# A change to a kernel

A Trainium2 kernel in raw Bass. Each change is traced through the code before it is run; then its result is given, and at the end why.

## The inputs

From the reference program:

~~~python
D_MODEL = 1024
BATCH = 1
SEQ = 256
DEPTH = 2
CTX_LEN = 256
GRID_W = 64
ROPE_BASE = 10000.0
EPS = 1e-6
Q_BLOCK = 128
MLA_HEADS = 8
MLA_Q_RANK = 256
MLA_KV_RANK = 128
MLA_NOPE = 64
MLA_ROPE = 32
MLA_V = 64
MLA_QK = MLA_NOPE + MLA_ROPE
CONV_CH = 512
CONV_W = 31
GQA_HEADS = 8
GQA_KV_HEADS = 2
GQA_HD = 64
N_BRANCH = 3
IN_SIZES = (MLA_Q_RANK, MLA_KV_RANK, MLA_ROPE, 2 * CONV_CH, GQA_HEADS * GQA_HD, GQA_KV_HEADS * GQA_HD, GQA_KV_HEADS * GQA_HD, N_BRANCH * D_MODEL)
D_IN = MLA_Q_RANK + MLA_KV_RANK + MLA_ROPE + 2 * CONV_CH + GQA_HEADS * GQA_HD + 2 * GQA_KV_HEADS * GQA_HD + N_BRANCH * D_MODEL
N_EXPERTS = 16
N_GROUPS = 4
EXPERTS_PER_GROUP = N_EXPERTS // N_GROUPS
TOP_K = 2
D_EXPERT = 512
kernel_name = "hybrid_mla_conformer_gqa_moe_dit"
_drawn_inputs = setup_inputs
def setup_inputs(seed: int = 0) -> dict:
    key = jax.random.key(seed)
    ks = jax.random.split(key, 32)
    cnt = [0]
    def nrm(shape, scale):
        k = ks[cnt[0]]
        cnt[0] += 1
        return scale * jax.random.normal(k, shape, jnp.float32)
    def gain(shape):
        return 1.0 + nrm(shape, 0.02)
    L, D, E, F = DEPTH, D_MODEL, N_EXPERTS, D_EXPERT
    return {
        'x': nrm((BATCH, SEQ, D), 1.0),
        'c': nrm((BATCH, D), 1.0),
        'ctx': nrm((BATCH, CTX_LEN, D), 1.0),
        'c_ctx': nrm((D,), 1.0),
        'w_mod': nrm((L, D, 6 * D), 0.5 * D ** -0.5),
        'b_mod': nrm((L, 6 * D), 0.02),
        'norm1_g': gain((L, D)),
        'norm2_g': gain((L, D)),
        'w_in': nrm((L, D, D_IN), D ** -0.5),
        'mla_q_norm': gain((L, MLA_Q_RANK)),
        'mla_kv_norm': gain((L, MLA_KV_RANK)),
        'mla_w_uq': nrm((L, MLA_Q_RANK, MLA_HEADS * MLA_QK), MLA_Q_RANK ** -0.5),
        'mla_w_ukv': nrm((L, MLA_KV_RANK, MLA_HEADS * (MLA_NOPE + MLA_V)), MLA_KV_RANK ** -0.5),
        'mla_q_gain': gain((L, MLA_QK)),
        'mla_k_gain': gain((L, MLA_QK)),
        'mla_w_o': nrm((L, MLA_HEADS * MLA_V, D), (MLA_HEADS * MLA_V) ** -0.5),
        'conv_w': nrm((L, CONV_W, CONV_CH), CONV_W ** -0.5),
        'conv_b': nrm((L, CONV_CH), 0.02),
        'conv_ln_g': gain((L, CONV_CH)),
        'conv_ln_b': nrm((L, CONV_CH), 0.02),
        'conv_w_o': nrm((L, CONV_CH, D), CONV_CH ** -0.5),
        'gqa_q_gain': gain((L, GQA_HD)),
        'gqa_k_gain': gain((L, GQA_HD)),
        'gqa_w_o': nrm((L, GQA_HEADS * GQA_HD, D), (GQA_HEADS * GQA_HD) ** -0.5),
        'w_out': nrm((L, D, D), D ** -0.5),
        'router_w': nrm((D, E), D ** -0.5),
        'router_bias': nrm((E,), 0.01),
        'moe_w_gate': nrm((L, E, D, F), D ** -0.5),
        'moe_w_up': nrm((L, E, D, F), D ** -0.5),
        'moe_w_down': nrm((L, E, F, D), F ** -0.5),
    }
def setup_inputs(seed=0):
    import zlib
    import numpy as np
    out = dict(_drawn_inputs(seed))
    spreads = {}
    factors = {'norm1_g': 8.0,
     'mla_q_norm': 8.0,
     'mla_kv_norm': 4.573,
     'mla_q_gain': 8.0,
     'mla_k_gain': 8.0,
     'conv_b': 10.697,
     'conv_ln_g': 3.034,
     'conv_ln_b': 4.478,
     'gqa_q_gain': 8.0,
     'gqa_k_gain': 8.0}
    for name, (base, spread) in spreads.items():
        noise = np.random.default_rng([zlib.crc32(name.encode()), seed]).standard_normal(out[name].shape)
        drawn = base * np.exp(spread * noise) if base else spread * noise
        out[name] = __import__('jax').numpy.asarray(drawn.astype(out[name].dtype))
    for name, factor in factors.items():
        out[name] = (out[name] * factor).astype(out[name].dtype)
    return out
~~~

## The kernel

This version passes the check below. Parts that the changes do not touch are left out, as marked.

~~~python
from contextlib import ExitStack
import concourse.bass as bass
from concourse import mybir
P = 128
D, SEQ, CTX, DEPTH = 1024, 256, 256, 2
LT, CT = SEQ // P, CTX // P
NT = LT + CT
KC = D // P
D_MOD = 6 * D
QR, KVR, ROPE, NOPE, VD, H = 256, 128, 32, 64, 64, 8
QK = NOPE + ROPE
CC, CW = 512, 31
GH, GKV, GD = 8, 2, 64
NE, NG, EG, F = 16, 4, 4, 512
GRID_W = 64
EPS = 1e-6
HALF = 512
COL_CQ, COL_CONV, COL_GQ = 0, QR + KVR + ROPE, QR + KVR + ROPE + 2 * CC
COL_GK = COL_GQ + GH * GD
COL_GATE = COL_GK + 2 * GKV * GD
D_IN = COL_GATE + 3 * D
W_CQKV = QR + KVR + ROPE
# ... lines 23 to 29 stand in the diff
U32 = mybir.dt.uint32
ALU = mybir.AluOpType
ACT = mybir.ActivationFunctionType
AX = mybir.AxisListType.X
C_ID, C_ROPE = 0, 128
ROPEW = 2 * (2 * 8) + 2 * (2 * 16)
C_ALL = C_ROPE + LT * ROPEW
# ... lines 37 to 69 left out
def backbone(nc, a, consts, out):
    with ExitStack() as ctx:
        sem = lambda n: ctx.enter_context(nc.semaphore(n))
        ps = [ctx.enter_context(nc.psum_tensor(f"bank{i}", [P, HALF], F32)) for i in range(8)]
        base = (nc.sbuf_base + 63) // 64 * 64
        def sb(name, at, shape, dt=F32):
            return nc.alloc_sbuf_tensor_at(name, [P, *shape], dt, offset=base + 4 * at)
# ... lines 77 to 79 left out
        ypad = sb("ypad", o + 2048, [4, 2, PADW])
        cv = sb("cv", o + 2048 + 8 * PADW, [4, 2, SEQ])
        q_tm = sb("q_tm", o, [NT, H, QK])
        kfull = sb("kfull", o + 3072, [NT, H, QK])
        o += 2048 + 8 * PADW + 2048
# ... lines 85 to 87 left out
        x_sb = sb("x_sb", o, [NT, D]); o += 4096
        hT = sb("hT", o, [KC, NT * P]); o += 4096
        rowA = sb("rowA", o, [2, D])
        rowB = sb("rowB", o + 2048, [2, D])
        merged = sb("merged", o, [NT, D]); o += 4096
        m0 = o
        cqkv = sb("cqkv", o, [NT, W_CQKV])
        normg = sb("normg", o, [D]); o += 4 * W_CQKV
# ... lines 96 to 100 left out
        rowG = sb("rowG", o, [2, D]); o += 2048
        headT = sb("headT", o, [2, 2, NT * P])
        htile = sb("htile", o, [2, D]); o += 2048
# ... lines 104 to 106 left out
        junk = sb("junk", o, [D]); o += 2048
# ... lines 108 to 111 left out
        def small(name, shape):
            nonlocal o
            t = sb(name, o, shape)
            n = 1
            for d in shape:
                n *= d
            o += (n + 7) // 8 * 8
            return t
        cst = small("cst", [C_ALL])
        qkg = small("qkg", [2 * QK + 2 * GD + NE])
        colg = small("colg", [3])
        crows = small("crows", [CC])
        convc = small("convc", [4, CW + 3])
        sT = small("sT", [2 * KC])
        ssum = small("ssum", [3, NT])
        wk = small("wk", [2, NT])
        rw = small("rw", [KC, NE])
        rowY = sb("rowY", o, [2, NT], U32)
        rowL = sb("rowL", o + 8, [2, NT], U32)
        toku = sb("toku", o + 16, [NT], U32)
        ni = sb("ni", o + 24, [32], I32)
        cur = sb("cur", o + 56, [2, 8], U32)
        o += 72
        rinv = small("rinv", [4])
# ... lines 136 to 142 stand in the diff
        assert base + 4 * o <= nc.sbuf_usable_end, (base + 4 * o - nc.sbuf_usable_end)
        e = m0 + 4 * W_CQKV
        xg = sb("xg", e, [2, D]); e += 2048
        yg = sb("yg", e, [2, D]); e += 2048
        xgT = sb("xgT", e, [2, KC, P]); e += 2048
        sg = sb("sg", e, [2, F]); e += 1024
        hh = sb("hh", e, [2, F]); e += 1024
        hhT = sb("hhT", e, [2, 4, P]); e += 1024
        r1 = sb("r1", e, [32, NT * NE]); e += 2048
        mods = sb("mods", m0 + 4 * W_CQKV + 1024, [D_MOD])
# ... lines 153 to 158 stand in the diff
        bnst = sb("bnst", m0 + 4 * W_CQKV + 1024 + 2048 + 2048 + 144, [NT, 8])
        mv = sb("mv", m0 + 4 * W_CQKV + 1024 + 2048 + 2048 + 176, [NT, 2])
        mod_d = nc.dram_tensor("mod_d", [2, DEPTH * D_MOD], F32, kind="Internal").ap()
        list_d = [nc.dram_tensor(f"list_d{l}", [P * LISTW, 1], U32, kind="Internal").ap() for l in range(DEPTH)]
        h2_d = [nc.dram_tensor(f"h2_d{l}", [(NT, LT)[l] * P, D], F32, kind="Internal").ap() for l in range(DEPTH)]
        y_d = [nc.dram_tensor(f"y_d{l}", [ITEMS * P, D], F32, kind="Internal").ap() for l in range(DEPTH)]
        ident = cst[:, C_ID:C_ID + P]
        bank = Banks([sem(f"bank_full{i}") for i in range(8)], [sem(f"bank_read{i}") for i in range(8)])
        s_cst, s_c, s_x, s_zero, s_out = sem("s_cst"), sem("s_c"), sem("s_x"), sem("s_zero"), sem("s_out")
        slab_in = [sem(f"slab_in{i}") for i in range(4)]
        mod_in = [sem(f"mod_in{i}") for i in range(4)]
        mod_full, mod_read = sem("mod_full"), sem("mod_read")
        mod_out = [sem(f"mod_out{i}") for i in range(MODG)]
        s_bias = sem("s_bias")
        s_silu_c, s_zset = sem("s_silu_c"), sem("s_zset")
        dve_step, act_step = sem("dve_step"), sem("act_step")
        names = ["pad", "sq", "sqm", "sqrt", "rows1", "rows2", "rows3", "rows4", "par", "h", "csq", "cn", "st", "nrm",
                 "nmax", "cvd", "lnv", "lns", "mg", "xm", "h2", "h2o", "rcst", "mask", "ni", "xf", "scat"]
        S = [{n: sem(f"{n}{l}") for n in names} for l in range(DEPTH)]
        mnames = ["gu", "sig", "h", "xt", "xtA", "xtD", "ht", "htA", "y", "yA", "yD", "cur"]
        M = [{n: sem(f"moe_{n}{l}") for n in mnames} for l in range(DEPTH)]
# ... lines 180 to 186 stand in the diff
            T = QT[l] - 1
            def win(c0, w):
                return [(w_cols(a["w_in"][l], c0, w), w)]
            def gates(b):
                for hf in range(2):
                    yield f"g{b}{hf}", win(COL_GATE + b * D + hf * HALF, HALF), (l, "g", b, hf, T)
            def branch(b):
                w = a[("mla_w_o", "conv_w_o", "gqa_w_o")[b]]
                yield f"o{b}", [(w[l].rearrange("(k p) n -> p k n", p=P), None)], (l, "o", b, 1, T)
            yield "b1", win(COL_CONV, CC), (l, "b1", T)
            yield "b2", win(COL_CONV + CC, CC), (l, "b2", T)
            yield "b0", win(COL_CQ, W_CQKV), (l, "b0", NT - 1)
            yield "b4", win(COL_GK, 2 * GKV * GD), (l, "b4", NT - 1)
            yield "b3", win(COL_GQ, GH * GD), (l, "b3", T)
            yield from gates(1)
            yield "up", None, (l, "ukv", NT - 1, 1)
            yield from branch(1)
            for b in MERGE:
                yield from branch(b)
                yield from gates(b)
            for hf in range(2):
                yield f"w{hf}", [(w_cols(a["w_out"][l], hf * HALF, HALF), HALF)], (l, "w", hf, T)
# ... lines 209 to 211 left out
        for l in range(DEPTH):
# ... lines 213 to 225 left out
        def plan_layer(l):
# ... lines 227 to 264 left out
            for kind in ("gqa", "mla"):
                for i, step in attn_order(l, kind):
# ... lines 267 to 270 left out
                    else:
                        bank.plan((l, kind, step, i), {"s": (2, 3), "pT": (4, 5), "pv": (6, 7)}[step])
# ... lines 273 to 290 left out
            if l + 1 < DEPTH:
                for j in range(MODB):
                    bank.plan((l, "mod", j), (2, 3, 6, 7))
        def par_count(l):
            return 16 * (11 if l == 0 else 10)
# ... lines 296 to 310 stand in the diff
            src = w.rearrange("o (k p) n -> p (o k) n", p=P)
            dst = slab[slot][:] if kind < 2 else slab[slot][:].rearrange("p (k j) n -> p k (j n)", k=4)
            sp.dma_start(dst, src).then_inc(m_in[l][slot], 16)
        def store_item(sp, l, m, u, item):
            sp.wait_ge(m["yA"], item + 2)
            sp.wait_ge(m["yD"], item + 2)
            sp.dma_start(y_d[l][bass.ds(item * P, P), :], yg[:, u, :]).then_inc(m_yo[l][u], 16)
        block = ctx.enter_context(nc.Block())
        @block.sync
        def _(sp):
            sp.dma_start(cst[:], consts[:, 0:C_ALL]).then_inc(s_cst, 16)
            sp.dma_start(crow[0:KC, :], a["c"].rearrange("o (k p) -> (o k) p", p=P)).then_inc(s_c, 16)
            sp.dma_start(crow[KC:2 * KC, :], a["c_ctx"].rearrange("(k p) -> k p", p=P)).then_inc(s_c, 16)
            w_v = a["w_mod"][0].rearrange("(k p) n -> p k n", p=P)
            with sp.Fori(0, MODG) as i:
                for u in range(4):
                    sp.wait_ge(mod_read, 4 * i + (u + 1))
                    sp.dma_start(slab[u][:], w_v[:, :, bass.ds((4 * i + u) * HALF, HALF)]).then_inc(mod_in[u], 16)
            for l in range(DEPTH):
                mine = [q for q in slab_plan if q[0] == l]
# ... lines 331 to 336 stand in the diff
                        flat = slab[slot][:].rearrange("p k n -> p (k n)")
                        uq = a["mla_w_uq"][l].rearrange("(k p) n -> p k n", p=P)
                        sp.dma_start(flat[:, 0:2 * H * QK].rearrange("p (k n) -> p k n", k=2), uq).then_inc(slab_in[slot], 16)
                        sp.dma_start(flat[:, 2 * H * QK:2 * H * QK + H * (NOPE + VD)], a["mla_w_ukv"][l]).then_inc(slab_in[slot], 16)
                        continue
                    ap, w = src[0]
                    if w is None:
                        dst = slab[slot][:].rearrange("p (k j) n -> p k (j n)", k=4)
                    else:
                        dst = slab[slot][:, :, 0:w]
                    sp.dma_start(dst, ap).then_inc(slab_in[slot], 16)
                m = M[l]
                def load_item(u, e):
                    for kind, w in enumerate(("moe_w_gate", "moe_w_up", "moe_w_down")):
                        yield kind, MSLOT[3 * u + kind], a[w][l][e]
                slot_last = {1: mine[13][5], 2: mine[14][5], 3: mine[15][5], 0: mine[16][5], 4: mine[12][5], 5: mine[12][5]}
                for u in range(2):
                    for kind, slot, w in load_item(u, slice(u, u + 1)):
                        bank.wait_full(sp, slot_last[slot])
                        load_expert(sp, l, slot, kind, w)
                        if (u, kind) == (0, 1) and l + 1 < DEPTH:
                            w_v = a["w_mod"][l + 1].rearrange("(k p) n -> p k n", p=P)
                            for j in range(MODB):
                                at = MODSLOT[j % 4]
                                bank.wait_full(sp, slot_last[at])
                                sp.dma_start(slab[at][:], w_v[:, :, j * HALF:(j + 1) * HALF]).then_inc(mod_in[at], 16)
                                slot_last[at] = (l, "mod", j)
                sp.wait_ge(S[l]["ni"], 1)
                pairs = sp.value_load(ni[0:1, ITEMS:ITEMS + 1], min_val=NE // 2, max_val=ITEMS // 2)
                with sp.Fori(1, pairs) as q:
                    for u in range(2):
                        e = sp.value_load(ni[0:1, bass.ds(2 * q + u, 1)], min_val=0, max_val=NE - 1)
                        for kind, slot, w in load_item(u, bass.ds(e, 1)):
                            if kind < 2:
                                sp.wait_ge(m["gu"], 4 * q + (2 * u - 4 + kind + 1))
                            else:
                                sp.wait_ge(m["y"], 4 * q + (2 * u - 4 + 2))
                            load_expert(sp, l, slot, kind, w)
                        store_item(sp, l, m, u, 2 * q + (u - 2))
                for u in range(2):
                    store_item(sp, l, m, u, 2 * pairs + (u - 2))
        @block.tensor
        def _(pe):
# ... lines 380 to 385 left out
            def pb(key):
                return ps[bank.at[key][0]]
            pe.wait_ge(s_cst, 16)
            pe.wait_ge(s_c, 32)
            pe.transpose(ps[7][:, 0:2 * KC], crow[0:2 * KC, :], ident[0:2 * KC, 0:2 * KC]).then_inc(mod_full, 1)
            pe.wait_ge(s_silu_c, 2)
            with pe.Fori(0, MODG) as i:
                for u in range(4):
# ... lines 394 to 397 left out
                    mm.then_inc(mod_full, 1)
# ... lines 399 to 409 left out
            for l in range(DEPTH):
# ... lines 411 to 481 left out
                U = attn_units(l)
                for kind in ("gqa", "mla"):
                    pe.wait_ge(s["nrm"], 1 if kind == "gqa" else 2)
                    d = QK if kind == "mla" else GD
                    kslot = (lambda h: h % 2) if kind == "mla" else (lambda h: h // 4)
                    for i, step in attn_order(l, kind):
# ... lines 488 to 507 left out
                        else:
                            bank.wait_read(pe, (l, kind, "pT", i))
# ... lines 510 to 513 left out
                    for i in range(len(U)):
                        if i >= len(U) - 2:
                            bank.wait_read(pe, (l, kind, "pv", i))
# ... lines 517 to 551 left out
                pe.wait_ge(s_zero, ZEROED)
# ... lines 553 to 573 left out
                G, UP, X0, X1, HT_, Y0, Y1 = (ps[i] for i in (2, 3, 4, 5, 6, 7, 0))
                def gather_T(item, u):
                    pe.wait_ge(m_xg[l][u], item)
                    for hf, X in enumerate((X0, X1)):
                        for c in range(4):
                            mm = pe.transpose(X[:, c * P:(c + 1) * P], xg[:, u, (4 * hf + c) * P:(4 * hf + c + 1) * P], ident)
                        mm.then_inc(m["xt"], 1)
# ... lines 581 to 585 left out
                for j in range(MODB - 4, MODB) if l + 1 < DEPTH else ():
                    bank.wait_read(pe, (l, "mod", j))
                pe.wait_ge(s["ni"], 1)
                pairs = pe.value_load(ni[0:1, ITEMS:ITEMS + 1], min_val=NE // 2, max_val=ITEMS // 2)
                gather_T(16, 0)
                with pe.Fori(0, pairs) as q:
                    for u in range(2):
# ... lines 593 to 596 left out
                        for slot, B, free in ((sg_, G, "sig"), (su_, UP, "h")):
                            pe.wait_ge(m_in[l][slot], 16 * q + 16)
                            pe.wait_ge(m[free], done)
                            for k in range(KC):
                                mm = pe.matmul(B[:], xgT[:, u, k, :], slab[slot][:, k, :], start=k == 0, stop=k == KC - 1)
# ... lines 602 to 617 left out
        def _(act):
            steps = [0]
            def step(ins):
                ins.then_inc(act_step, 1)
                steps[0] += 1
                act.wait_ge(act_step, steps[0])
            def copy_of(key, dst, src):
                bank.wait_full(act, key)
# ... lines 626 to 635 stand in the diff
            for l in range(DEPTH):
                T, s, m = QT[l], S[l], M[l]
                def square(n, t):
                    if n:
                        act.wait_ge(s["sq"], n)
                    act.activation(junk[:], x_sb[:, t, :], ACT.Square, accum_out=ssum[:, 0, t:t + 1]).then_inc(s["sq"], 1)
                def root(n, t):
                    act.wait_ge(s["sqm"], n + 1)
                    act.activation(ssum[:, 2, t:t + 1], ssum[:, 1, t:t + 1], ACT.Sqrt).then_inc(s["sqrt"], 1)
# ... lines 645 to 648 left out
                def conv_input_gates():
                    for t in range(T):
                        key = (l, "b2", t)
                        bank.wait_full(act, key)
                        if t >= 2:
                            bank.wait_read(act, (l, "b1", t - 2))
                        bank.read(act.activation(sgt[:, t % 2, :], pb(key)[:], ACT.Sigmoid), key)
                if l == 0:
# ... lines 657 to 667 stand in the diff
                    for g in range(MODG):
                        act.wait_ge(mod_out[g], 16)
                else:
                    for t in range(NT):
                        act.wait_ge(S[l - 1]["xf"], t + 1)
                        square(t, t)
                        root(t, t)
# ... lines 675 to 681 left out
                for c in range(4):
                    key = (l, "yT", c)
                    copy_of(key, ypad[:, c, 0:T // LT, CW // 2:CW // 2 + SEQ], pb(key)[:, 0:T * P].rearrange("p (s n) -> p s n", n=SEQ))
# ... lines 685 to 687 left out
                for t in range(NT):
                    bank.wait_read(act, (l, "b0", t))
                    if t < T:
                        act.activation(junk[:, 0:QR], cqkv[:, t, 0:QR], ACT.Square, accum_out=cstat[:, t, 0:1])
                    ins = act.activation(junk[:, QR:QR + KVR], cqkv[:, t, QR:QR + KVR], ACT.Square, accum_out=cstat[:, t, 1:2])
# ... lines 693 to 701 left out
                def conv_gate(hf):
                    for t in range(T):
                        key = (l, "g", 1, hf, t)
                        bank.wait_full(act, key)
                        bank.read(act.activation(merged[:, t, hf * HALF:(hf + 1) * HALF], pb(key)[:], ACT.Sigmoid), key)
                conv_gate(0)
                for c in range(3):
# ... lines 709 to 711 left out
                    bank.read(act.activation(cT[:, c, 0:n], pb(key)[:, 0:n], ACT.Identity, scale=colg[:, c:c + 1]), key)
# ... lines 713 to 715 left out
                for c in range(4):
                    key = (l, "zT", c)
                    bank.wait_full(act, key)
                    bank.read(act.activation(zT[:, c, 0:T * P], pb(key)[:, 0:T * P], ACT.Silu, scale=convc[:, c, CW + 1:CW + 2],
                                             bias=convc[:, c, CW + 2:CW + 3]), key)
# ... lines 721 to 735 left out
                U = attn_units(l)
                for kind in ("gqa", "mla"):
                    d = QK if kind == "mla" else GD
                    kslot = (lambda h: h % 2) if kind == "mla" else (lambda h: h // 4)
                    scale = float(d) ** -0.5
                    for i, stage in attn_order(l, kind):
# ... lines 742 to 747 left out
                        h, t = U[i]
                        n = keys_of[t][1] - keys_of[t][0]
                        if stage == "s":
                            act.wait_ge(s["nmax"], (len(U) if kind == "mla" else 0) + i + 1)
                            bank.wait_full(act, key)
# ... lines 753 to 759 stand in the diff
                            copy_of(key, probT[:, i % 2, 0:n, :], pb(key)[:, 0:n * P].rearrange("p (j q) -> p j q", q=P))
                    for c in range(4):
                        key = (l, kind, "oT", c)
                        dst = oT_mla if kind == "mla" else oT_gqa
                        copy_of(key, dst[:, c, 0:T * P], pb(key)[:, 0:T * P])
                i, used = 0, []
                for b in MERGE:
                    for hf in range(2):
                        for t in range(T):
# ... lines 769 to 773 left out
                            bank.read(act.activation(sgt[:, i % 2, :], pb(key)[:], ACT.Sigmoid), key)
# ... lines 775 to 779 left out
                stored = []
                def h2_store(t):
                    if t not in stored:
                        stored.append(t)
                        act.wait_ge(s["h2"], t + 1)
                        act.dma_start(h2_d[l][t * P:(t + 1) * P, :], htile[:, t % 2, :]).then_inc(s["h2o"], 16)
                for t in range(T):
# ... lines 787 to 792 left out
                    root(NT + t, t)
# ... lines 794 to 798 left out
                bank.read(act.activation(r1[:, R_S, 0:T * NE], pb(key)[:, 0:T * NE], ACT.Sigmoid), key)
                if l + 1 < DEPTH:
# ... lines 801 to 806 left out
                X0, HT_, Y0 = ps[4], ps[6], ps[7]
                for name in ("sig", "htA", "yA"):
                    act.sem_inc(m[name], 1)
                for u in range(2):
                    act.sem_inc(m_yo[l][u], 16)
                act.wait_ge(s["ni"], 1)
                pairs = act.value_load(ni[0:1, ITEMS:ITEMS + 1], min_val=NE // 2, max_val=ITEMS // 2)
                act.wait_ge(m["xt"], 1)
                act.activation(xgT[:, 0, 0:4, :], X0[:].rearrange("p (c n) -> p c n", c=4), ACT.Copy).then_inc(m["xtA"], 1)
                with act.Fori(0, pairs) as q:
                    for u in range(2):
# ... lines 818 to 820 left out
                        act.activation(sg[:, u, :], ps[2][:], ACT.Silu).then_inc(m["sig"], 1)
                        act.wait_ge(m["xt"], 4 * q + (2 * u + 3))
# ... lines 823 to 826 left out
                        act.wait_ge(m_yo[l][u], 16 * q + 16)
                        act.activation(yg[:, u, 0:HALF], Y0[:], ACT.Copy).then_inc(m["yA"], 1)
            for t in range(LT):
                act.wait_ge(S[DEPTH - 1]["xf"], t + 1)
                act.dma_start(out[0, t * P:(t + 1) * P, :], x_sb[:, t, :]).then_inc(s_out, 16)
            act.wait_ge(s_out, 16 * LT)
        @block.vector
        def _(dve):
            steps = [0]
            def step(ins):
                ins.then_inc(dve_step, 1)
                steps[0] += 1
                dve.wait_ge(dve_step, steps[0])
            def pb(key):
# ... lines 841 to 855 stand in the diff
                    dve.wait_ge(mod_full, 4 * i + (u + 2))
                    cols = mods[0:2, bass.ds((4 * i + u) * HALF, HALF)]
                    TT(cols, ps[u][0:2, :], cols, ALU.add).then_inc(mod_read, 1)
            for l in range(DEPTH):
                T, s, m = QT[l], S[l], M[l]
                def scales(k, rows, n_rows, n):
                    dve.wait_ge(S[k][rows], n_rows)
                    for r in range(n):
                        ins = STT(out=rowA[:, r, :], in0=rowA[:, r, :], scalar=1.0, in1=normg[:], op0=ALU.add, op1=ALU.mult)
                    step(ins)
                def normalise(k, n, t, free, done):
                    dve.wait_ge(S[k]["sqrt"], n + 1)
                    step(dve.reciprocal(ssum[:, 2, t:t + 1], ssum[:, 2, t:t + 1]))
                    free(k, t)
                    step(STT(out=htile[:, t % 2, :], in0=x_sb[:, t, :], scalar=ssum[:, 2, t:t + 1], in1=rowA[:, t // LT, :],
                             op0=ALU.mult, op1=ALU.mult))
                    TT(htile[:, t % 2, :], htile[:, t % 2, :], rowB[:, t // LT, :], ALU.add).then_inc(S[k][done], 1)
                def free1(k, t):
# ... lines 874 to 883 stand in the diff
                    key = (l, "b1", t)
                    bank.wait_read(dve, (l, "b2", t))
                    bank.wait_full(dve, key)
# ... lines 887 to 892 left out
                def cn():
                    dve.wait_ge(s["csq"], 2)
                    TS(cstat[:, :, 0:1], cstat[:, :, 0:1], 1.0 / QR, EPS, ALU.mult, ALU.add)
                    TS(cstat[:, :, 1:2], cstat[:, :, 1:2], 1.0 / KVR, EPS, ALU.mult, ALU.add).then_inc(s["csq"], 1)
                    dve.wait_ge(s["csq"], 4)
                    step(dve.reciprocal(cstat[:], cstat[:]))
                    for t in range(NT):
                        if t < T:
                            TS(cqkv[:, t, 0:QR], cqkv[:, t, 0:QR], cstat[:, t, 0:1], None, ALU.mult)
                        ins = TS(cqkv[:, t, QR:QR + KVR], cqkv[:, t, QR:QR + KVR], cstat[:, t, 1:2], None, ALU.mult)
                    ins.then_inc(s["cn"], 1)
                ns = T // LT
                for pair in ((0, 1), (2, 3)):
                    tap = {}
                    for w in range(CW):
                        for c in pair:
                            src = ypad[:, c, 0:ns, w:w + SEQ]
                            acc = cv[:, c, 0:ns, :]
                            if w == 0:
                                bank.wait_read(dve, (l, "yT", c))
                                ins = TS(acc, src, convc[:, c, 0:1], convc[:, c, CW:CW + 1], ALU.mult, ALU.add)
                            else:
                                dve.wait_ge(dve_step, tap[c])
                                ins = STT(out=acc, in0=src, scalar=convc[:, c, w:w + 1], in1=acc, op0=ALU.mult, op1=ALU.add)
# ... lines 917 to 931 left out
                TS(mv[:, 0:T, 1:2], mv[:, 0:T, 1:2], EPS, None, ALU.add).then_inc(s["lnv"], 1)
                dve.wait_ge(s["lns"], 1)
                step(dve.reciprocal(mv[:, 0:T, 1:2], mv[:, 0:T, 1:2]))
                for t in range(T):
                    key = (l, "cvb", t)
                    bank.read(TS(ybuf[:, t, :], pb(key)[:], mv[:, t, 0:1], mv[:, t, 1:2], ALU.subtract, ALU.mult), key)
# ... lines 938 to 970 left out
                def gains(parts, t):
# ... lines 972 to 981 left out
                    for x, c0, c1, g, d, dst, f, r in parts(t):
# ... lines 983 to 985 left out
                        v = dst.rearrange("p h (a b f) -> p h a b f", a=2, b=2)
                        x1, x2 = v[:, :, :, 0, :], v[:, :, :, 1, :]
                        r0 = C_ROPE + t * ROPEW + r
                        cs, sn = (cst[:, r0 + k * 2 * f:r0 + (k + 1) * 2 * f].rearrange("p (a f) -> p a f", f=f).unsqueeze(1)
                                  .to_broadcast([P, hs, 2, f]) for k in range(2))
# ... lines 991 to 998 left out
                def conv_branch(hf):
                    for t in range(T):
# ... lines 1001 to 1003 left out
                        dst = merged[:, t, hf * HALF:(hf + 1) * HALF]
                        bank.read(TT(dst, pb(key)[:], dst, ALU.mult), key)
                step(dve.memset(stat[:], 1.0))
                statistics(parts_a)
                TS(stat[:, :, 0:10], stat[:, :, 0:10], 1.0 / GD, EPS, ALU.mult, ALU.add)
                TS(stat[:, :, 10:HEAD_A], stat[:, :, 10:HEAD_A], 1.0 / ROPE, EPS, ALU.mult, ALU.add).then_inc(s["st"], 1)
                dve.wait_ge(s["st"], 2)
                step(dve.reciprocal(stat[:, :, 0:HEAD_A], stat[:, :, 0:HEAD_A]))
                for t in range(NT):
                    gains(parts_a, t)
                dve.sem_inc(s["nrm"], 1)
                statistics(parts_b)
                TS(stat[:, :, HEAD_A:27], stat[:, :, HEAD_A:27], 1.0 / NOPE, EPS, ALU.mult, ALU.add)
                TS(stat[:, :, 27:35], stat[:, :, 27:35], 1.0 / ROPE, EPS, ALU.mult, ALU.add).then_inc(s["st"], 1)
                conv_branch(0)
                dve.wait_ge(s["st"], 4)
                step(dve.reciprocal(stat[:, :, HEAD_A:35], stat[:, :, HEAD_A:35]))
                for t in range(NT):
                    ins = dve.tensor_copy(kfull[:, t, :, NOPE:QK], kpe[:, t, :].unsqueeze(1).to_broadcast([P, H, ROPE]))
                for t in range(NT):
                    gains(parts_b, t)
                dve.sem_inc(s["nrm"], 1)
                conv_branch(1)
                U = attn_units(l)
                for kind in ("gqa", "mla"):
                    d = QK if kind == "mla" else GD
                    for i, stage in attn_order(l, kind):
# ... lines 1031 to 1036 left out
                        h, t = U[i]
                        n = keys_of[t][1] - keys_of[t][0]
                        if stage == "s":
                            bank.wait_full(dve, key)
                            step(dve.reduce_max(mxs[:, i % 4:i % 4 + 1], pb(key)[:, 0:n * P], AX))
# ... lines 1042 to 1048 stand in the diff
                            bank.read(TS(o_tm[:, t, h * VD:(h + 1) * VD], pb(key)[:, 0:VD], rinv[:, i % 4:i % 4 + 1], None, ALU.mult), key)
                i = 0
                for b in MERGE:
                    for hf in range(2):
                        for t in range(T):
# ... lines 1054 to 1056 left out
                            dst = merged[:, t, hf * HALF:(hf + 1) * HALF]
                            bank.read(TT(tmp[:], pb(key)[:], sgt[:, i % 2, :], ALU.mult), key)
                            bank.wait_read(dve, key)
                            ins = TT(dst, dst, tmp[:], ALU.add)
# ... lines 1061 to 1070 left out
                dve.wait_ge(s["rows2"], 16 * (T // LT))
                for hf in range(2):
                    if hf:
                        scales(l, "rows3", 16 * (3 if T <= LT else 5), T // LT)
                    for t in range(T):
# ... lines 1076 to 1078 left out
                        bank.read(TT(tmp[:], pb(key)[:], rowG[:, t // LT, cols], ALU.mult), key)
                        bank.wait_read(dve, key)
                        ins = TT(x_sb[:, t, cols], x_sb[:, t, cols], tmp[:], ALU.add)
                        ins.then_inc(s["xm"], 1)
                        dve.wait_ge(s["xm"], hf * T + t + 1)
                        if hf and t:
                            mean(l, NT + t - 1, t - 1)
                            normalise(l, NT + t - 1, t - 1, free2, "h2")
                mean(l, NT + T - 1, T - 1)
                normalise(l, NT + T - 1, T - 1, free2, "h2")
                def modulation(js):
                    if l + 1 < DEPTH:
# ... lines 1091 to 1095 left out
                dve.wait_ge(s_bias, 32 if l + 1 < DEPTH else 16)
# ... lines 1097 to 1180 left out
                step(TT(b3, rcst[:, R_LT:R_LT + NE * NE].rearrange("p (e f) -> p e f", f=NE), over.unsqueeze(1).to_broadcast([P, NE, NE]), ALU.mult))
# ... lines 1182 to 1186 left out
                step(TS(npair, V, 1.0, float(NE // 2), ALU.is_ge, ALU.add))
                for x in (3.0, 5.0, 7.0):
                    step(STT(out=npair, in0=V, scalar=x, in1=npair, op0=ALU.is_ge, op1=ALU.add))
                i3 = big[:, 0:8 * NE].rearrange("p (e f) -> p e f", f=NE)
                step(TT(i3, incl.unsqueeze(1).to_broadcast([P, 8, NE]), rcst[:, R_IT:R_IT + 8].unsqueeze(2).to_broadcast([P, 8, NE]), ALU.is_le))
                step(RED(fl[:, 8:16], i3, AX, ALU.add))
                TS(ni[:, NE:ITEMS], fl[:, 8:16], float(NE - 1), None, ALU.min)
                dve.tensor_copy(ni[:, 0:NE], rcst[:, R_EID:R_EID + NE])
                TS(ni[:, ITEMS + 2:ITEMS + 3], npair, 4.0, -2.0, ALU.mult, ALU.add)
                TS(ni[:, ITEMS + 3:ITEMS + 4], npair, 4.0, 2.0, ALU.mult, ALU.add)
                TS(ni[:, ITEMS + 1:ITEMS + 2], npair, 16.0, 16.0, ALU.mult, ALU.add)
                dve.tensor_copy(ni[:, ITEMS:ITEMS + 1], npair).then_inc(s["ni"], 1)
                p_ = picked(1, te(pos))
                e_ = picked(2, rcst[:, R_EID:R_EID + NE].unsqueeze(1).to_broadcast([P, T, NE]))
                b_ = picked(3, ob.unsqueeze(1).to_broadcast([P, T, NE]))
                gt, j_, it, sl = (res[:, 8 * k:8 * k + 2 * T] for k in (4, 5, 6, 7))
                step(TS(gt, p_, float(P), None, ALU.is_ge))
                step(STT(out=j_, in0=p_, scalar=float(2 * P), in1=gt, op0=ALU.is_ge, op1=ALU.add))
                step(STT(out=j_, in0=p_, scalar=float(3 * P), in1=j_, op0=ALU.is_ge, op1=ALU.add))
                step(STT(out=it, in0=j_, scalar=float(NE - 1), in1=b_, op0=ALU.add, op1=ALU.add))
# ... lines 1207 to 1209 left out
                step(STT(out=sl, in0=j_, scalar=-float(P), in1=p_, op0=ALU.mult, op1=ALU.add))
                for k in range(2):
                    cols = slice(k * T, (k + 1) * T)
                    STT(out=rowY[:, k, 0:T], in0=it[:, cols], scalar=float(P), in1=sl[:, cols], op0=ALU.mult, op1=ALU.add)
                    ins = STT(out=rowL[:, k, 0:T], in0=sl[:, cols], scalar=float(LISTW), in1=it[:, cols], op0=ALU.mult, op1=ALU.add)
                ins.then_inc(s["mask"], 1)
                modulation(range(4, MODB))
                if l + 1 < DEPTH:
                    for g in range(MODG):
                        dve.wait_ge(mod_out[g], 32)
                UP, X1, Y1 = ps[3], ps[5], ps[0]
                for name in ("h", "yD"):
                    dve.sem_inc(m[name], 1)
                pairs = dve.value_load(ni[0:1, ITEMS:ITEMS + 1], min_val=NE // 2, max_val=ITEMS // 2)
                dve.wait_ge(m["xt"], 2)
                dve.tensor_copy(xgT[:, 0, 4:8, :], X1[:].rearrange("p (c n) -> p c n", c=4)).then_inc(m["xtD"], 1)
                with dve.Fori(0, pairs) as q:
                    for u in range(2):
# ... lines 1228 to 1231 left out
                        dve.wait_ge(m["xt"], 4 * q + (2 * u + 4))
                        dve.tensor_copy(xgT[:, 1 - u, 4:8, :], X1[:].rearrange("p (c n) -> p c n", c=4)).then_inc(m["xtD"], 1)
                        dve.wait_ge(m["y"], 4 * q + (2 * u + 2))
                        dve.wait_ge(m_yo[l][u], 16 * q + 16)
                        dve.tensor_copy(yg[:, u, HALF:D], Y1[:]).then_inc(m["yD"], 1)
                if l + 1 < DEPTH:
# ... lines 1238 to 1255 stand in the diff
                pool.dma_start(dst, row.to_broadcast([dst.shape[0], row.shape[-1]])).then_inc(done, 16)
            def mod_row(l, which, r):
                return mod_d[r:r + 1, l * D_MOD + which * D:l * D_MOD + (which + 1) * D]
            def parameters(l):
# ... lines 1260 to 1272 left out
            def rows1(l):
                spread(normg[:], a["norm1_g"][l:l + 1, :], S[l]["rows1"])
# ... lines 1275 to 1279 left out
            parameters(0)
            pool.dma_start(rw[:], a["router_w"].rearrange("(k p) e -> p k e", p=P)).then_inc(s_zero, 16)
            pool.memset(ypad[:], 0.0).then_inc(S[0]["pad"], 1)
            rows1(0)
# ... lines 1284 to 1300 stand in the diff
                    spread(rowB[:, r, :], mod_row(l, 3, r), s["rows3"])
                    spread(rowA[:, r, :], mod_row(l, 4, r), s["rows3"])
                pool.wait_ge(s["xm"], 2 * T)
                pool.dma_start(rcst[:], consts[:, C_ALL:C_ALL + R_ALL]).then_inc(s["rcst"], 16)
                if l + 1 < DEPTH:
# ... lines 1306 to 1308 left out
                pool.wait_ge(s_zero, ZEROED)
                for t in range(T):
                    for k in range(2):
                        pool.indirect_dma_start(list_d[l], bass.IndirectOffsetOnAxis(ap=rowL[:, k, t:t + 1], axis=0), toku[:, t:t + 1], None).then_inc(s["scat"], 16)
# ... lines 1313 to 1316 left out
                pool.wait_ge(s["ni"], 1)
                pairs = pool.value_load(ni[0:1, ITEMS:ITEMS + 1], min_val=NE // 2, max_val=ITEMS // 2)
                stored = pool.value_load(ni[0:1, ITEMS + 1:ITEMS + 2], min_val=16, max_val=16 * ITEMS)
                def gather(u):
                    pool.indirect_dma_start(xg[:, u, :], None, h2_d[l], bass.IndirectOffsetOnAxis(ap=cur[:, u, 0:1], axis=0)).then_inc(m_xg[l][u], 16)
# ... lines 1322 to 1327 left out
                if l + 1 < DEPTH:
# ... lines 1329 to 1331 left out
                if l + 1 < DEPTH:
                    pool.wait_ge(s["h2"], T)
                    rows1(l + 1)
                with pool.Fori(4, 2 * pairs + 2, 2) as i:
                    pool.wait_ge(m["xt"], 2 * i - 4)
                    for u in range(2):
                        take(u, bass.ds(i - 2 + u, 1)).then_inc(m["cur"], 1)
                    for u in range(2):
                        pool.wait_ge(s["ni"], 1)
                        pool.wait_ge(m["cur"], i)
                        gather(u)
                before_last = pool.value_load(ni[0:1, ITEMS + 2:ITEMS + 3], min_val=1, max_val=4 * ITEMS)
                pool.wait_ge(s["ni"], 1)
                pool.wait_ge(m["xt"], before_last)
                gather(0)
                pool.wait_ge(s["ni"], 1)
                pool.wait_ge(m["gu"], before_last)
                for r in range(n):
                    spread(rowC[:, r, :], mod_row(l, 5, r), s["rows4"])
# ... lines 1351 to 1367 stand in the diff
def constants():
    import numpy as np
    f = np.float32
# ... lines 1371 to 1373 left out
    for tile in range(LT):
        rows = slice(tile * P, (tile + 1) * P)
        at = C_ROPE + tile * ROPEW
        for dim in (ROPE // 2, GD // 2):
            inv = (f(10000.0) ** (-np.arange(0, dim, 2, dtype=f) / f(dim))).astype(f)
            ang = np.concatenate([pos[:, None].astype(f) * inv[None, :] for pos in (n // GRID_W, n % GRID_W)], axis=1)
            for fn in (np.cos, np.sin):
                t[:, at:at + dim] = fn(ang[rows]).astype(f)
# ... lines 1382 to 1392 left out
def kernel(**inputs):
# ... lines 1394 to 1405 left out
    out = nc.dram_tensor("out", (1, SEQ, D), F32, kind="ExternalOutput").ap()
    backbone(nc, aps, consts, out)
    return _run(nc, [arrays], core_ids=[0]).results[0]["out"]
~~~

## The check

Each version is built for the chip and then run in the instruction-level simulator with its race detector on. The run must end, and the outputs must be finite and agree with the reference within bounds. A version can fail by a data race, a semaphore race, a deadlock, NaN or inf, wrong values, a read of memory that it has not written, or a refusal by the build. The simulator fills memory that was never written with NaN and refuses most reads of bytes that still belong to an earlier tile.

## Change 1, to the kernel above

~~~diff
--- before.py
+++ after.py
@@ -23,7 +23,7 @@
 ITEMS = 24
 LISTW = ITEMS + 2
 PADW = SEQ + CW - 1
-ZEROED = 16 * 11
+ZEROED = 16 * 5
 HEAD_A = GH + GKV + 1
 F32 = mybir.dt.float32
 I32 = mybir.dt.int32
@@ -136,7 +136,7 @@
         mxs = small("mxs", [4])
         cstat = small("cstat", [NT, 2])
         nmax = small("nmax", [4])
-        rsum = small("rsum", [4])
+        rsum = small("rsum", [8])
         zero = sb("zero", o, [LISTW], U32)
         lst = sb("lst", o, [LISTW], U32)
         o += 32
@@ -153,6 +153,9 @@
         crow = sb("crow", m0 + 4 * W_CQKV + 1024 + 3 * 2048, [P])
         csig = sb("csig", m0 + 4 * W_CQKV + 1024 + 3 * 2048 + P, [2 * KC])
         rowC = sb("rowC", 16384, [2, D])
+        xg2 = sb("xg2", 16384 + 2048 + 8 * PADW, [2, D])
+        yg2 = sb("yg2", 16384 + 4096 + 8 * PADW, [2, D])
+        chosen = [(xg[:, t % 2, :], yg[:, t % 2, :]) if t < 2 else (xg2[:, t % 2, :], yg2[:, t % 2, :]) for t in range(NT)]
         ropt = sb("ropt", m0 + 4 * W_CQKV + 1024 + 2048 + 2048 + 256, [4, 256])
         kpe = sb("kpe", m0 + 4 * W_CQKV + 1024 + 2048 + 2048 + 1280, [NT, ROPE])
         stat = sb("stat", m0 + 4 * W_CQKV + 1024 + 2048 + 2048, [NT, 35])
@@ -180,7 +183,7 @@
         m_in = [[sem(f"moe_in{l}_{i}") for i in range(6)] for l in range(DEPTH)]
         m_xg = [[sem(f"moe_xg{l}_{i}") for i in range(2)] for l in range(DEPTH)]
         m_yo = [[sem(f"moe_yo{l}_{i}") for i in range(2)] for l in range(DEPTH)]
-        m_yk = [sem(f"moe_yk{i}") for i in range(2)]
+        m_yk = [sem(f"moe_yk{i}") for i in range(NT)]
         QT = [NT, LT]
         keys_of = [(0, NT) if t < LT else (LT, NT) for t in range(NT)]
         def slabs(l):
@@ -296,15 +299,15 @@
         def attn_order(l, kind):
             U = attn_units(l)
             yield 0, "head"
-            for i in range(len(U) + 2):
+            for i in range(len(U) + 3):
                 if i + 1 < len(U) and U[i + 1][1] == 0:
                     yield U[i + 1][0], "head"
                 if i < len(U):
                     yield i, "s"
-                if 1 <= i <= len(U):
-                    yield i - 1, "pT"
-                if i >= 2:
-                    yield i - 2, "pv"
+                if 2 <= i <= len(U) + 1:
+                    yield i - 2, "pT"
+                if i >= 3:
+                    yield i - 3, "pv"
         for l in range(DEPTH):
             plan_layer(l)
         def load_expert(sp, l, slot, kind, w):
@@ -331,6 +334,9 @@
                 for n, (_, name, src, slot, loads, last) in enumerate(mine):
                     if n >= 4:
                         bank.wait_full(sp, mine[n - 4][5])
+                    elif l and n == 1:
+                        for t in range(NT):
+                            sp.wait_ge(m_yk[t], 32 * l)
                     elif l == 0:
                         sp.wait_ge(mod_read, MODB + 1 + slot)
                     if name == "up":
@@ -626,10 +632,11 @@
                 bank.read(act.activation(dst, src, ACT.Copy), key)
             def pb(key):
                 return ps[bank.at[key][0]]
+            act.wait_ge(mod_full, 1)
+            act.activation(csig[:], ps[7][:, 0:2 * KC], ACT.Sigmoid).then_inc(s_silu_c, 1)
+            act.wait_ge(mod_full, 4)
             act.dma_start(x_sb[:, 0:LT, :], a["x"].rearrange("o (t p) d -> p (o t) d", p=P)).then_inc(s_x, 16)
             act.dma_start(x_sb[:, LT:NT, :], a["ctx"].rearrange("o (t p) d -> p (o t) d", p=P)).then_inc(s_x, 16)
-            act.wait_ge(mod_full, 1)
-            act.activation(csig[:], ps[7][:, 0:2 * KC], ACT.Sigmoid).then_inc(s_silu_c, 1)
             def modulation_out(l, g):
                 w = D_MOD // MODG
                 act.dma_start(mod_d[:, l * D_MOD + g * w:l * D_MOD + (g + 1) * w], mods[0:2, g * w:(g + 1) * w]).then_inc(mod_out[g], 16)
@@ -657,11 +664,11 @@
                     act.wait_ge(s_x, 32)
                     for t in range(NT):
                         square(t, t)
-                    for t in range(NT):
-                        root(t, t)
                     for g in range(MODG):
                         act.wait_ge(mod_read, 4 * (g + 1) + 4)
                         modulation_out(l, g)
+                    for t in range(NT):
+                        root(t, t)
                     for t in range(T):
                         h_copies("h", t)
                     conv_input_gates()
@@ -753,7 +760,7 @@
                             if i >= 2:
                                 bank.wait_full(act, (l, kind, "pT", i - 2))
                             bank.read(act.activation(prob[:, i % 2, 0:n * P], pb(key)[:, 0:n * P], ACT.Exp,
-                                                     bias=nmax[:, i % 4:i % 4 + 1], scale=scale, accum_out=rsum[:, i % 4:i % 4 + 1]), key)
+                                                     bias=nmax[:, i % 4:i % 4 + 1], scale=scale, accum_out=rsum[:, i % 8:i % 8 + 1]), key)
                         elif stage == "pT":
                             if i >= 2:
                                 bank.wait_full(act, (l, kind, "pv", i - 2))
@@ -841,15 +848,12 @@
                 return ps[bank.at[key][0]]
             TT, TS, STT, RED = dve.tensor_tensor, dve.tensor_scalar, dve.scalar_tensor_tensor, dve.tensor_reduce
             dve.sem_inc(mod_read, 4)
-            dve.memset(rowC[:], 0.0)
             dve.memset(zero[:], 0).then_inc(s_zset, 1)
             dve.wait_ge(s_silu_c, 1)
             TT(sT[:], ps[7][:, 0:2 * KC], csig[:], ALU.mult).then_inc(s_silu_c, 1)
             def mean(l, n, t):
                 dve.wait_ge(S[l]["sq"], n + 1)
                 TS(ssum[:, 1, t:t + 1], ssum[:, 0, t:t + 1], 1.0 / D, EPS, ALU.mult, ALU.add).then_inc(S[l]["sqm"], 1)
-            for t in range(NT):
-                mean(0, t, t)
             dve.wait_ge(s_bias, 16)
             with dve.Fori(0, MODG) as i:
                 for u in range(4):
@@ -874,10 +878,11 @@
                     if t >= 2:
                         bank.wait_full(dve, (k, "h", t - 2, 1))
                 if l == 0:
+                    for t in range(NT):
+                        mean(0, t, t)
                     scales(0, "rows1", 16 * 5, 2)
                     for t in range(NT):
                         normalise(0, t, t, free1, "h")
-                    dve.wait_ge(s_zero, ZEROED)
                     for g in range(MODG):
                         dve.wait_ge(mod_out[g], 16)
                 for t in range(T):
@@ -1042,7 +1047,7 @@
                             TS(nmax[:, i % 4:i % 4 + 1], mxs[:, i % 4:i % 4 + 1], -float(d) ** -0.5, None, ALU.mult).then_inc(s["nmax"], 1)
                         elif stage == "pv":
                             bank.wait_read(dve, (l, kind, "s", i))
-                            step(dve.reciprocal(rinv[:, i % 4:i % 4 + 1], rsum[:, i % 4:i % 4 + 1]))
+                            step(dve.reciprocal(rinv[:, i % 4:i % 4 + 1], rsum[:, i % 8:i % 8 + 1]))
                             bank.wait_full(dve, key)
                             if kind == "mla" and i == 0:
                                 bank.wait_full(dve, (l, "gqa", "oT", 3))
@@ -1238,18 +1243,15 @@
                     scales(l + 1, "rows1", 16 * 5, 2)
                 dve.wait_ge(s["rows4"], 16 * (T // LT))
                 for t in range(T):
-                    u = t % 2
-                    dve.wait_ge(m_yk[u], 32 * (l * NT // 2 + t // 2 + 1))
-                    step(TS(yg[:, u, :], yg[:, u, :], wk[:, 1, t:t + 1], None, ALU.mult))
-                    step(STT(out=yg[:, u, :], in0=xg[:, u, :], scalar=wk[:, 0, t:t + 1], in1=yg[:, u, :], op0=ALU.mult, op1=ALU.add))
-                    step(TT(yg[:, u, :], yg[:, u, :], rowC[:, t // LT, :], ALU.mult))
-                    TT(x_sb[:, t, :], x_sb[:, t, :], yg[:, u, :], ALU.add).then_inc(s["xf"], 1)
-                    if l + 1 < DEPTH and t:
-                        mean(l + 1, t - 1, t - 1)
-                        normalise(l + 1, t - 1, t - 1, free1, "h")
-                if l + 1 < DEPTH:
-                    mean(l + 1, NT - 1, NT - 1)
-                    normalise(l + 1, NT - 1, NT - 1, free1, "h")
+                    y1, y2 = chosen[t]
+                    dve.wait_ge(m_yk[t], 32 * (l + 1))
+                    step(TS(y2, y2, wk[:, 1, t:t + 1], None, ALU.mult))
+                    step(STT(out=y2, in0=y1, scalar=wk[:, 0, t:t + 1], in1=y2, op0=ALU.mult, op1=ALU.add))
+                    step(TT(y2, y2, rowC[:, t // LT, :], ALU.mult))
+                    TT(x_sb[:, t, :], x_sb[:, t, :], y2, ALU.add).then_inc(s["xf"], 1)
+                    if l + 1 < DEPTH:
+                        mean(l + 1, t, t)
+                        normalise(l + 1, t, t, free1, "h")
         @block.gpsimd
         def _(pool):
             def spread(dst, row, done):
@@ -1284,17 +1286,22 @@
             pool.wait_ge(s_zset, 1)
             for l in range(DEPTH):
                 pool.dma_start(list_d[l].rearrange("(p w) o -> p (w o)", p=P), zero[:]).then_inc(s_zero, 16)
-                for h in range(4):
-                    rows = y_d[l][(NE + 2 * h) * P:(NE + 2 * h + 2) * P, :]
-                    pool.dma_start(rows.rearrange("(i p) d -> p i d", p=P), rowC[:]).then_inc(s_zero, 16)
             for l in range(DEPTH):
                 T, s, m = QT[l], S[l], M[l]
                 n = T // LT
+                if l == 0:
+                    pool.wait_ge(s["nrm"], 2)
+                    pool.memset(normg[:], 0.0).then_inc(s_zset, 1)
+                    pool.wait_ge(s_zset, 2)
+                    for k in range(DEPTH):
+                        rows = y_d[k][NE * P:ITEMS * P, :].rearrange("(i p) d -> p i d", p=P)
+                        pool.dma_start(rows, normg[:].unsqueeze(1).to_broadcast([P, ITEMS - NE, D])).then_inc(s_zero, 16)
                 bank.wait_full(pool, (l, "mla", "oT", 3))
                 for g in range(1, MODG):
                     pool.wait_ge(mod_out[g], 16 * (l + 1))
                 for r in range(n):
                     spread(rowG[:, r, :], mod_row(l, 2, r), s["rows2"])
+                pool.wait_ge(s_zero, ZEROED)
                 spread(normg[:], a["norm2_g"][l:l + 1, :], s["rows3"])
                 bank.wait_full(pool, (l, "mT", T - 1, 1))
                 for r in range(n):
@@ -1351,17 +1358,14 @@
                 if l + 1 < DEPTH:
                     pool.memset(ypad[:], 0.0).then_inc(S[l + 1]["pad"], 1)
                 all_xt = pool.value_load(ni[0:1, ITEMS + 3:ITEMS + 4], min_val=1, max_val=4 * ITEMS)
-                for t in range(T):
-                    u = t % 2
+                for v in range(2):
                     pool.wait_ge(s["ni"], 1)
-                    if t == 0:
-                        for v in range(2):
-                            pool.wait_ge(m_yo[l][v], stored)
-                        pool.wait_ge(m["xt"], all_xt)
-                    if t >= 2:
-                        pool.wait_ge(s["xf"], t - 1)
-                    for k, dst in ((0, xg), (1, yg)):
-                        pool.indirect_dma_start(dst[:, u, :], None, y_d[l], bass.IndirectOffsetOnAxis(ap=rowY[:, k, t:t + 1], axis=0)).then_inc(m_yk[u], 16)
+                    pool.wait_ge(m_yo[l][v], stored)
+                pool.wait_ge(s["ni"], 1)
+                pool.wait_ge(m["xt"], all_xt)
+                for t in range(T):
+                    for k in range(2):
+                        pool.indirect_dma_start(chosen[t][k], None, y_d[l], bass.IndirectOffsetOnAxis(ap=rowY[:, k, t:t + 1], axis=0)).then_inc(m_yk[t], 16)
 _INS = ["x", "c", "ctx", "c_ctx", "w_mod", "b_mod", "norm1_g", "norm2_g", "w_in", "mla_q_norm", "mla_kv_norm", "mla_w_uq",
         "mla_w_ukv", "mla_q_gain", "mla_k_gain", "mla_w_o", "conv_w", "conv_b", "conv_ln_g", "conv_ln_b", "conv_w_o",
         "gqa_q_gain", "gqa_k_gain", "gqa_w_o", "w_out", "router_w", "router_bias", "moe_w_gate", "moe_w_up", "moe_w_down"]
~~~

### Trace

1. Hunks in order.
- `ZEROED` goes from 176 to 80. `rsum` grows from 4 to 8.
- `xg2` is put at word 16384+2048+8*PADW and `yg2` 2048 words above; `chosen[t]` picks the pair. `m_yk` has NT semaphores instead of 2.
- `attn_order`: pT lags s by 2, pv by 3.
- sync: the second slab load of layer 1 waits on all `m_yk`.
- ACT: the sigmoid comes first, the x loads follow `mod_full` 4; `root` goes behind `modulation_out`; exp accumulates into `rsum[i % 8]`.
- DVE: the `rowC` memset goes, `mean(0, ...)` moves past the modulation loop, the `s_zero` wait goes, the pv reciprocal reads `i % 8`, and the tail uses `chosen` and normalises tile t at once.
- Pool: the `y_d` zero fill moves behind `nrm` 2 with `normg` as source; an `s_zero` wait precedes the `norm2_g` spread; the final gathers lose their `xf` waits.

2. `s_zero` count. `rw` gives 16, two `list_d` fills 32, two `y_d` fills 32: 80 = `16 * 5`. The old total was 1+2+8 = 11. No wait is for a partial value, so different increments cannot satisfy it. Closed.

3. New fill. `y_d[k][NE * P:ITEMS * P, :]` has rows 2048 to 3071, which rearrange to [128, 8, 1024]; the source is `normg` broadcast to [P, 8, D]. A repeated source is allowed by the Trainium skill; only repeated destinations are dangerous. The memset increments `s_zset` to 2 and pool waits for 2. The 1 came from DVE and pool had waited for it already, so 2 means both.

4. Is `normg` free at `nrm` 2? It shares word m0 with `cqkv`. `cqkv` is read by the ACT squares (DVE waits `csq` in `cn`), by DVE `cn`, `statistics(parts_a)` and `gains(parts_a)`, and by the PE transposes that feed `cT`. `nrm` 2 follows `gains(parts_b)`, whose inputs are projections of `cT`, so those transposes are complete. The old `normg` read in `scales(0, "rows1")` lies earlier on DVE. The next writer is `spread(normg[:], a["norm2_g"]...)`, now behind `pool.wait_ge(s_zero, ZEROED)`, so the fills have finished reading. Lines 96 to 100, which could place another name at m0, are left out; the printed `o += 4 * W_CQKV` moves later names past the area.

5. Fill against item stores. Does sync write rows of `y_d` for items 16 and up before the zeros land? PE runs `pe.wait_ge(s_zero, ZEROED)` before the expert loop; its products lead to `yA`, `yD`, then `store_item`. Ordered. Could pool hang on `nrm`? PE's printed wait stands after attention, DVE's early one is deleted, and pool has already issued `parameters(0)` and `rows1(0)`. No cycle.

6. The removed DVE wait protected `rowC` (word 16384, where `q_tm` also is) as source of the old fills. No fill reads `rowC` now, and its next content is the `rows4` spread. `zero` and `rw` have their own space. Closed.

7. Startup. ACT waits `mod_full` 4: one transpose and three groups of `KC` matmuls. Those need `s_silu_c` 2, from the sigmoid (now earlier) and the DVE multiply, and slabs sync loads at `mod_read` 1 to 4, given by `dve.sem_inc(mod_read, 4)`. No x is needed. Then ACT squares without needing a mean (it waits only `sq`), issues `modulation_out` as DVE's loop raises `mod_read`, and takes roots. DVE leaves its loop, runs four means, waits `rows1`, then `sqrt`. The first blocks of `mod_d` are issued by ACT before any root, so no circle exists. `mean` still writes before `sqm` rises.

8. Attention, layer 0, 32 units per kind. Trips: i=0: s0; i=1: s1; i=2: s2, pT0; i=3: s3, pT1, pv0; middle i=16: s16, pT14, pv13; i=33: pT31, pv30; i=34: pv31. All units appear once. Layer 1 has 16 and ends at i=18.

9. Deadlock question at i=16. ACT exp(16) waits `(pT, 14)` full. PE issues s16, then pT14, which needs exp(14) and the bank of pT12 read; ACT does pT12 at trip 14. PE pv13 needs the copy pT13, done by ACT at trip 15. ACT pT14 waits pv12 full, issued by PE at trip 15. PE s16 needs the bank of s14 read, by exp(14). DVE s16 needs only s16 full; DVE pv13 needs exp(13). No wait points forward in a circle. The left-out head steps keep their place relative to s.

10. Small slots. `nmax[16 % 4]` last served exp(12); DVE did pv12 at trip 15 behind `bank.wait_read(dve, (l, kind, "s", i))`. Exactly enough for a lag of 3. `rsum[16 % 8]` last held unit 8, reciprocated behind a `step`. Between kinds, exp 0 of mla waits `nmax` number len(U)+1, which DVE gives after every gqa pv. `prob` and `probT` slots in mla units 0 and 1 are covered because PE's mla s0 and pT0 come after all gqa pT and pv, and the Trainium skill states that matmuls complete in program order. `small` rounds 4 and 8 both to 8 words, so the space is unchanged.

11. Addresses of the new pair. PADW is 286, so `xg2` covers words 20720 to 22767. With the `rowC` base 16384 taken as `o`, `cv` is at o+2048+2288 = 20720, the same range. `ypad` ends at 20720 and `rowC` at 18432, so the `ypad` memset and the `rows4` spread miss it. `yg2` covers 22768 to 24815. `x_sb` starts after lines 85 to 87, which are left out; whether 2048 words stand there cannot be checked.

12. Are these words idle when gathered into? Pool first waits `m_yo[l][v] >= stored` for both v, so the last items are stored and every expert matmul that read any expert slab is finished, with every slab load consumed through `m_in`. It also waits `all_xt`, freeing `xg`. `yg` is free by `m_yo`. So all four gather pairs may be in flight at once.

13. Who overwrites the pair later? `cv` in layer 1 is written by DVE after its own tail; uses of the area above need layer 1's h tiles, and h tile 3 needs `normalise(1, 3, ...)`, after the `xf` increment that follows the last read of `y2`. Layer 1 has T = 2 and uses only `xg` and `yg`.

14. `m_yk`. Layer 0 puts 32 on each of four; DVE waits `32 * (l + 1)` = 32. Layer 1 raises the first two to 64. Each value is the full sum of two DMAs, so no partial count passes. Sync waits `32 * l` = 32 on all four, after its final stores were issued; pool's gathers need only those stores and earlier work. No hang.

15. Tail order. `normalise(1, 2, ...)` now precedes `xf` of tile 3. It needs `sqrt` 3: ACT waits `xf` 3, squares, roots. `free1` needs `(1, "h", 0, 1)` full, which follows from normalise 0. A left-out ACT copy between tiles would concern an earlier h tile, already produced. Tile 3 comes after `xf` 4. `mean` waits `sq` t+1, supplied by the same ACT step. Closed.

16. Nothing printed fails. The riskiest access is the gather into `yg2`, whose timing is closed by the `m_yo` waits but whose upper bound rests on unprinted allocations; next is the `normg` memset, closed by `pool.wait_ge(s["nrm"], 2)`. The forecast is that the version passes, with a data race as the main alternative.

Verdict before the run: it passes the check (chance of passing: 82 in 100).

### Result

The version passed the check.

## Why change 1 passed

A near version failed with a data race:

~~~text
RaceCondition: Single-core race (core 0)
WRITE(xg2_117) without proper synchronization with prior op WRITE(ypad_56) which is Pool instruction #97, but this WRITE is only synchronized with Pool instructions through #91. The current op is SDMA packets on SWDGE queue 0 (qPoolDynamic) engines 0,1,2,3,4,5,6,7,8,9,10,11,12,13,14,15 (#78 on engine 0).
Prior Instruction I-8817 :  PL Memset out=[dt.float32@ypad_56_set:[[2288, 128], [1, 2288]]] mode=Const constant=0  update:S[pad1]++1
[cut]
~~~

From that version to this one:

~~~diff
--- before.py
+++ after.py
@@ -154,6 +154,6 @@
         csig = sb("csig", m0 + 4 * W_CQKV + 1024 + 3 * 2048 + P, [2 * KC])
         rowC = sb("rowC", 16384, [2, D])
-        xg2 = sb("xg2", 16384 + 4096, [2, D])
-        yg2 = sb("yg2", 16384 + 6144, [2, D])
+        xg2 = sb("xg2", 16384 + 2048 + 8 * PADW, [2, D])
+        yg2 = sb("yg2", 16384 + 4096 + 8 * PADW, [2, D])
         chosen = [(xg[:, t % 2, :], yg[:, t % 2, :]) if t < 2 else (xg2[:, t % 2, :], yg2[:, t % 2, :]) for t in range(NT)]
         ropt = sb("ropt", m0 + 4 * W_CQKV + 1024 + 2048 + 2048 + 256, [4, 256])
~~~

The tightest spot is the Pool tail between layers. `pool.memset(ypad[:], 0.0).then_inc(S[l + 1]["pad"], 1)` is followed by gathers into `chosen[t][k]`. The waits printed between them are on `ni`, `m_yo` and `m["xt"]`; none is on `pad`. The memset therefore has to be disjoint from the gather targets.

The addresses provide that. `ypad` is `[4, 2, PADW]` with `PADW` = 286, so 2288 words per partition. With its `o` taken as 16384, as `rowC`'s literal address suggests, it covers words 18432 to 20719. `xg2` starts at 16384 + 2048 + 2288 = 20720, the next word.

In the near version `xg2` started at 20480, so 240 words overlapped. Its message names that pair: `WRITE(xg2_117)` against `WRITE(ypad_56)`, a Pool memset of 2288 elements updating `pad1`. The gather was synchronized with Pool instructions only through #91, while the memset is #97.

The deciding rule comes from the message and the code: a DMA write that overlaps an earlier Pool write must wait for its completion, even when Pool issues both. Moving both buffers up by 240 words removes the overlap without a wait. What the near version does on a chip is not run.

The trace in hindsight. Step 11 decided it: it places `xg2` at 20720, the end of `ypad`, so the memset misses it. It took the base as `o`; the near message and this pass fit that. Step 7 is false at "it waits only `sq`": `act.wait_ge(s_x, 32)` stands before the layer 0 squares. ACT itself has issued those loads, so nothing hangs. Step 6 is false at "`zero` and `rw` have their own space": `zero` and `lst` are both allocated at the same `o`. The uses of `lst` are left out, so only the pass speaks for their order.

Step 13's "uses of the area above need layer 1's h tiles" is a guess over left-out allocations, and step 14 does not tie the new `m_yk` wait before a slab load to memory reuse. Step 16 ranks `yg2` and the `normg` memset as riskiest and passes over the `xg2` edge. The pass settles, for the simulator, the doubt about what lies above word 22768.

To carry over. When a new DMA buffer is laid over reused SBUF at a literal address, compute its first and last word against every buffer the issuing engine has just written. Where they overlap, look for a wait that covers that write, or an explicit drain, since issuing both from Pool did not order them here.
